# A change to a kernel

A Trainium2 kernel in raw Bass for eight cores. Each change is traced through the code before it is run; then its result is given, and at the end why.

## The inputs

From the reference program:

~~~python
D_MODEL = 1024
BATCH = 4
SEQ = 8192
DEPTH = 4
N_MIXERS = 2
EPS = 1e-6
CHUNK = 128
A_WIDTH = 2 * D_MODEL
A_GROUPS = 8
A_GROUP_DIM = A_WIDTH // A_GROUPS
B_WINDOWS = (2, 4, 8, 16)
B_GROUPS = len(B_WINDOWS)
B_WIDTH = D_MODEL
B_GROUP_DIM = B_WIDTH // B_GROUPS
D_FF = ((8 * D_MODEL + 3 * 256 - 1) // (3 * 256)) * 256
N_A_LAYERS = (DEPTH + 1) // 2
N_B_LAYERS = DEPTH // 2
kernel_name = 'hybrid_gmlp_pool_swiglu_trunk'
def setup_inputs(seed: int = 0) -> dict:
    key = jax.random.key(seed)
    ks = jax.random.split(key, 20)
    f32 = jnp.float32
    d = D_MODEL
    x = jax.random.normal(ks[0], (BATCH, SEQ, d), f32)
    a_w_in = jax.random.normal(ks[1], (N_A_LAYERS, d, 2 * A_WIDTH), f32) * d ** -0.5
    a_ln_g = 1.0 + 0.02 * jax.random.normal(ks[2], (N_A_LAYERS, A_WIDTH), f32)
    a_ln_b = 0.02 * jax.random.normal(ks[3], (N_A_LAYERS, A_WIDTH), f32)
    a_w_s = jnp.tril(jax.random.normal(ks[4], (N_A_LAYERS, A_GROUPS, CHUNK, CHUNK), f32) * CHUNK ** -0.5)
    a_b_s = 1.0 + 0.1 * jax.random.normal(ks[5], (N_A_LAYERS, A_GROUPS, CHUNK), f32)
    a_w_out = jax.random.normal(ks[6], (N_A_LAYERS, A_WIDTH, d), f32) * A_WIDTH ** -0.5
    b_w_in = jax.random.normal(ks[7], (N_B_LAYERS, d, B_WIDTH), f32) * d ** -0.5
    b_w_grp = jax.random.normal(ks[8], (N_B_LAYERS, B_GROUPS, B_GROUP_DIM, B_GROUP_DIM), f32) * B_GROUP_DIM ** -0.5
    b_scale = 1.0 + 0.1 * jax.random.normal(ks[9], (N_B_LAYERS, B_WIDTH), f32)
    b_w_out = jax.random.normal(ks[10], (N_B_LAYERS, B_WIDTH, d), f32) * B_WIDTH ** -0.5
    mix_pre_g = 1.0 + 0.02 * jax.random.normal(ks[11], (DEPTH, d), f32)
    mix_post_g = 1.0 + 0.02 * jax.random.normal(ks[12], (DEPTH, d), f32)
    ffn_pre_g = 1.0 + 0.02 * jax.random.normal(ks[13], (DEPTH, d), f32)
    ffn_post_g = 1.0 + 0.02 * jax.random.normal(ks[14], (DEPTH, d), f32)
    ffn_w_gate = jax.random.normal(ks[15], (DEPTH, d, D_FF), f32) * d ** -0.5
    ffn_w_up = jax.random.normal(ks[16], (DEPTH, d, D_FF), f32) * d ** -0.5
    ffn_w_down = jax.random.normal(ks[17], (DEPTH, D_FF, d), f32) * D_FF ** -0.5
    return {'x': x, 'a_w_in': a_w_in, 'a_ln_g': a_ln_g, 'a_ln_b': a_ln_b,
            'a_w_s': a_w_s, 'a_b_s': a_b_s, 'a_w_out': a_w_out,
            'b_w_in': b_w_in, 'b_w_grp': b_w_grp, 'b_scale': b_scale, 'b_w_out': b_w_out,
            'mix_pre_g': mix_pre_g, 'mix_post_g': mix_post_g,
            'ffn_pre_g': ffn_pre_g, 'ffn_post_g': ffn_post_g,
            'ffn_w_gate': ffn_w_gate, 'ffn_w_up': ffn_w_up, 'ffn_w_down': ffn_w_down}
~~~

## The kernel

This version passes the check below. Parts that the changes do not touch are left out, as marked.

~~~python
import numpy as np
import concourse.bass as bass
import concourse.mybir as mybir
from concourse.bass_utils import run_bass_kernel_spmd
F32 = mybir.dt.float32
BF16 = mybir.dt.bfloat16
I32 = mybir.dt.int32
AF = mybir.ActivationFunctionType
ALU = mybir.AluOpType
AX = mybir.AxisListType
NCORES = 8
# ... lines 12 to 19 stand in the diff
EPS = 1e-6
MAGIC = float(0x5F3759DF)
GC_LNG, GC_LNB, GC_BSC, GC_N = 0, 32, 64, 80
BASE = 16512
PIECE = 8192
W_BYTES = 135168
DN_OFF = NJP * PIECE
class Op:
    __slots__ = ("eng", "fn", "deps", "sig", "sigidx", "dsem", "dval", "pos", "gidx", "clk", "ckey")
    def __init__(self, eng, fn, dsem=None, dval=0):
        self.eng = eng
        self.fn = fn
        self.deps = []
        self.sig = False
        self.sigidx = 0
        self.dsem = dsem
        self.dval = dval
class Sched:
    ENGS = ("pe", "act", "dve", "pool", "sp")
    def __init__(self):
        self.ops = {e: [] for e in self.ENGS}
        self.res = {}
        self.dma_count = {}
        self.eclk = {e: {} for e in self.ENGS}
        self.gcount = 0
    def add(self, eng, fn, reads=(), writes=(), dsem=None, after=()):
        if dsem is not None:
            self.dma_count[dsem] = self.dma_count.get(dsem, 0) + 16
            op = Op(eng, fn, dsem, self.dma_count[dsem])
            op.ckey = ("dma", id(dsem))
# ... lines 50 to 57 left out
        res = self.res
# ... lines 59 to 88 left out
        rkey = op.ckey if op.dsem is None else (op.ckey, op.pos)
# ... lines 90 to 99 left out
    def emit(self, nc, engsem):
# ... lines 101 to 133 left out
        with nc.Block() as block:
# ... lines 135 to 147 left out
            def _(e):
                run("sp", e)
                for sem, cnt in self.dma_count.items():
                    e.wait_ge(sem, cnt)
def split_chunks(n):
    sizes = {0: [4] * (n // 4), 1: [4] * (n // 4 - 2) + [3] * 3, 2: [4] * (n // 4 - 1) + [3] * 2,
             3: [4] * (n // 4) + [3]}[n % 4]
    out = []
    c = 0
    for s in sizes:
        out.append(list(range(c, c + s)))
# ... lines 159 to 175 stand in the diff
    w_dn = dram("w_dn", [4, 128, NJ * D])
    w_av = dram("w_av", [2, 4, 128, 4096])
    w_au = dram("w_au", [2, 4, 128, 4096])
    w_ao = dram("w_ao", [2, 128, 16 * D])
    w_bi = dram("w_bi", [2, 128, KC * D])
    w_bo = dram("w_bo", [2, 128, KC * D])
    w_bg = dram("w_bg", [2, 128, 4 * 2 * 256])
    gains = dram("gains", [16, D])
    gvec_d = dram("gvec", [128, GC_N])
    wsT_d = dram("a_w_sT", [2, 128, 1024])
# ... lines 186 to 192 stand in the diff
            self.esz = 2 if dt == BF16 else 4
            self.off = off
            self.cols = cols
            self.t = nc.alloc_sbuf_tensor_at(name, [128, cols], dt, offset=BASE + off)
        def v(self, c0=0, n=None):
# ... lines 198 to 203 stand in the diff
            lo = self.off + c0 * self.esz
            hi = lo + n * self.esz
            return tuple(range(lo // KG, (hi + KG - 1) // KG))
    o = W_BYTES
    NXR, NHB, NST = 4, 2, 8
    XR = [Buf("XR%d" % i, o + i * 4096, 1024, F32) for i in range(NXR)]
    o += NXR * 4096
    HB = [Buf("HB%d" % i, o + i * 2048, 1024, BF16) for i in range(NHB)]
    o += NHB * 2048
    TMP = Buf("TMP", o, 1024, F32)
    MSA = [Buf("MSA%d" % i, o + i * 2048, 512, F32) for i in range(2)]
    o += 4096
    GPRE = Buf("GPRE", o, 1024, F32)
    o += 4096
    GPOST = Buf("GPOST", o, 1024, F32)
# ... lines 219 to 221 left out
    GREG = o
    G = Buf("G", GREG, NJ * T, BF16)
    SG = Buf("SG", GREG + 24576, 512, F32)
    XP = [Buf("XP%d" % i, GREG + i * 4096, 1024, F32) for i in range(2)]
    U = Buf("U", GREG + 8192, 16 * T, BF16)
    MSA.append(Buf("MSA2", GREG + 24576, 512, F32))
    NP = 3
    PL = [Buf("PL%d" % i, GREG + 12288 + i * 2048, 1024, BF16) for i in range(NP)]
    P = [Buf("P%d" % i, GREG + 12288 + (NP + i) * 2048, 1024, BF16) for i in range(NP)]
# ... lines 231 to 236 left out
    GV = Buf("GV", o, GC_N, F32)
# ... lines 238 to 240 left out
    ST = [Buf("ST%d" % i, o + i * 64, 16, F32) for i in range(NST)]
    o += NST * 64
    assert BASE + o <= 229344, o
    GU = [Buf("GU%d" % i, i * PIECE, 4096, BF16) for i in range(NJP)]
    DN = Buf("DN", DN_OFF, NJ * D, BF16)
    WV = [Buf("WV%d" % i, 16384 + i * PIECE, 4096, BF16) for i in range(4)]
    WU = [Buf("WU%d" % i, 49152 + i * PIECE, 4096, BF16) for i in range(4)]
    WO = Buf("WO", 81920, 16 * D, BF16)
    BIAS = Buf("BIAS", 0, 2048, F32)
    BSB = Buf("BSB", 4096, 1024, F32)
    WSM = Buf("WSM", 8192, 1024, BF16)
    WSA = [Buf("WSA%d" % i, b, 1024, F32) for i, b in enumerate((GREG + 16384, 10240))]
    GP0 = Buf("GP0", 10240, 1024, F32)
    MASK = Buf("MASK", 14336, 128, F32)
    V = [Buf("V%d" % i, 114688 + i * 4096, 2048, BF16) for i in range(4)]
    JV = Buf("JV", 131072, 2048, BF16)
    JK = Buf("JK", 131072, 1024, BF16)
    IDF = Buf("IDF", 131072, 128, F32)
# ... lines 259 to 265 stand in the diff
    engsem = {e: nc.alloc_semaphore("sem_" + e) for e in ("pe", "act", "dve", "pool")}
    sems = {}
    def sem(name):
        if name not in sems:
            sems[name] = nc.alloc_semaphore("s_" + name)
        return sems[name]
    def dma(q, name, out, in_, reads, writes, after=()):
        return S.add(q, lambda e: e.dma_start(out=out, in_=in_), reads, writes, dsem=sem(name), after=after)
    def mm(out, lhsT, rhs, start, stop, reads, writes):
        return S.add("pe", lambda e: e.matmul(out, lhsT=lhsT, rhs=rhs, start=start, stop=stop), reads, writes)
    def act(out, in_, func, reads, writes, scale=None, accum=None):
        kw = {}
        if scale is not None:
            kw["scale"] = scale
        if accum is not None:
            kw["accum_out"] = accum
        return S.add("act", lambda e: e.activation(out=out, in_=in_, func=func, **kw), reads, writes)
    def dve(fn, reads, writes):
        return S.add("dve", fn, reads, writes)
    def kb(b, n=1):
        return tuple(("ps", b + i) for i in range(n))
    def bank(b, n=512):
        return ps[:, b * 512:b * 512 + n]
    rot = {"b": 0, "st": 0, "hb": 0, "nhb": NHB}
# ... lines 290 to 293 left out
    def pair():
        if rot["b"] % 2:
            rot["b"] = (rot["b"] + 1) % 8
        b = rot["b"]
        rot["b"] = (b + 2) % 8
        return b
    def stat():
        rot["st"] = (rot["st"] + 1) % NST
        return rot["st"]
    def hbuf():
        rot["hb"] = (rot["hb"] + 1) % rot["nhb"]
        return rot["hb"]
# ... lines 306 to 321 stand in the diff
    def load_gain(buf, name, r, after=()):
        dma("sp", name, buf.v(), gains[r].partition_broadcast(128), (), buf.k(), after)
    last = {"pe": None, "t": 0, "tr": None, "wl": None}
    cnt = {"xp": len(first.chunks), "xr": 0, "pre": 0, "post": 0}
    def xp_load(after=()):
        q = cnt["xp"]
        if q >= len(pre_list):
            return
        cnt["xp"] = q + 1
        b = XP[q % 2]
        dma("sp", "xp%d" % (q % 2), b.v(), x_in[pre_list[q][1]], (), b.k(), after)
    def xr_load(after=()):
        q = cnt["xr"]
        if q >= len(post_list):
            return None
        cnt["xr"] = q + 1
        t, c = post_list[q]
# ... lines 339 to 345 stand in the diff
        dve(lambda e: e.tensor_scalar(out=x, in0=b.v(0, w), scalar1=EPS * 256.0, scalar2=None, op0=ALU.add), ks, ks)
        dve(lambda e: e.tensor_scalar(out=y.bitcast(I32), in0=x.bitcast(I32), scalar1=-0.5, scalar2=MAGIC,
                                      op0=ALU.mult, op1=ALU.add), ks, ks)
        for a in (3.0, 12.0):
            if w == 1:
                dve(lambda e: e.scalar_tensor_tensor(out=c, in0=y, scalar=y, in1=x, op0=ALU.mult, op1=ALU.mult),
                    ks, ks)
            else:
                dve(lambda e: e.tensor_tensor(out=c, in0=y, in1=y, op=ALU.mult), ks, ks)
# ... lines 355 to 369 stand in the diff
        t, c = pre_list[q]
        xb = XR[q] if t is first else XP[q % 2]
        hb = HB[hbuf()]
        s = stat()
        op = square(xb.v(), xb.k(), hb if t is first else JK, s, 0)
        rstd(s, 1)
        normed(xb, GP0, hb, s, 0)
        if t.idx > 1:
            o_, keys = hcols(t, t.chunks.index(c))
            S.add("sp", lambda e: e.dma_start_transpose(out=o_, in_=hb.v()), hb.k(), keys,
                  dsem=sem("tr%d_%d" % (t.idx % 2, t.chunks.index(c))))
        if t is not first:
            xp_load()
        return op, hb
    def tr0(t, ci, hb):
        o_, keys = hcols(t, ci)
        b = single()
        pb = bank(b).bitcast(BF16)
        for k in range(KC):
            p_, i_ = pb[:, k * 128:(k + 1) * 128], hb.v(k * 128, 128)
            S.add("pe", lambda e, p_=p_, i_=i_: e.transpose(p_, i_, IDN.v()), hb.k(k * 128, 128) + IDN.k(), kb(b))
        return act(o_, pb.rearrange("p (k t) -> p k t", k=KC), AF.Copy, kb(b), keys)
    hq = []
    def hload(i):
        if i - 1 < len(tiles):
            hall(tiles[i - 1])
        if i < len(tiles) and tiles[i].pidx > 0:
            for ci in range(len(tiles[i].chunks)):
# ... lines 398 to 405 stand in the diff
    def hstep():
        if hq:
            hone()
        if hq and hq[0][0].idx <= last["t"] + 1:
            hone()
    def hall(t):
        while hq and hq[0][0] is t:
            hone()
    pending = []
# ... lines 415 to 423 stand in the diff
    def flush():
        if not pending:
            return
        q, t, c = pending[0]
        s, i = stat(), hbuf()
        if t.pidx < npass - 1:
            square(XR[q % NXR].v(), XR[q % NXR].k(), JK if t.kind == "A" and not t.last else HBX[i], s, 0)
            rstd(s, 1)
        finish(s, 0, HBX[i], i)
    def post(b):
        q = cnt["post"]
# ... lines 435 to 456 stand in the diff
            load_gain(GPOST, "gpost", gain_row(t.pidx + 1, True))
        pending.append((q, t, c))
        if t.kind != "B" and not (t.kind == "A" and t.last):
            hstep()
    deferred = []
    todo = []
    def wload(name, buf, c0, n, ap, after=()):
        after = list(after) + ([last["tr"]] if last["tr"] is not None else [])
        last["wl"] = dma("pool", name, buf.v(c0, n), ap, (), buf.k(c0, n), after)
        return last["wl"]
    def ld_gu(l, jp, after=()):
        return wload("gu%d" % jp, GU[jp], 0, 4096, w_gu[l, jp], after)
    def ld_dn(l, q, after=()):
        n = min(4096, NJ * D - q * 4096)
        wload("dn%d" % q, DN, q * 4096, n, w_dn[l][:, q * 4096:q * 4096 + n], after)
    def ld_v(j, q, after=()):
        return wload("av%d" % q, WV[q], 0, 4096, w_av[j, q], after)
    def ld_u(j, q, after=()):
        return wload("au%d" % q, WU[q], 0, 4096, w_au[j, q], after)
    def ld_o(j, q, after=()):
        wload("ao%d" % q, WO, q * 4096, 4096, w_ao[j][:, q * 4096:(q + 1) * 4096], after)
    def ld_bi(j, q):
        wload("bi%d" % q, WBI, q * 4096, 4096, w_bi[j][:, q * 4096:(q + 1) * 4096])
    def ld_bo(j, q):
        wload("bo%d" % q, WBO, q * 4096, 4096, w_bo[j][:, q * 4096:(q + 1) * 4096])
    def ld_b(j, jp):
        if jp == 0:
            dma("sp", "wgf", WGF.v(), w_bg[j], (), WGF.k())
# ... lines 485 to 491 stand in the diff
        dma("sp", "ws", WSA[j].v(), wsT_d[j], (), WSA[j].k())
        dma("sp", "mask", MASK.v(), maskT_d, (), MASK.k())
    def ld_bs(j):
# ... lines 495 to 505 stand in the diff
            deferred.pop(0)()
    def run_todo(op):
        if todo:
            todo.pop(0)([op])
    def tile_f(t):
        last["t"] = t.idx
        rot["nhb"] = NHB
        l, n, h = t.layer, t.n, t.h
        np_ = next_pass(t) if t.last else None
        order = list(range(NJ))
        if t.i == 0 and passes[t.pidx - 1][0] == "A":
            order = list(range(4, 8)) + list(range(0, 4)) + list(range(8, NJ))
        hall(t)
        for jn, j in enumerate(order):
            jp, jj = divmod(j, 2)
            b = pair()
# ... lines 522 to 533 stand in the diff
                        ld_ws(np_[1] // 2)
                        ld_bs(np_[1] // 2)
                    elif 2 <= jp < 6:
                        ld_v(np_[1] // 2, jp - 2)
                else:
                    ld_b(np_[1] // 2, jp)
            if jn == 2 and not deferred:
                flush()
            if jn % 2 == 1:
                run_todo(pe)
                run_deferred()
        hload(t.idx + 2)
# ... lines 546 to 553 stand in the diff
            post(b)
    def setup_ws(j):
        dve(lambda e: e.tensor_tensor(
            out=WSM.v().rearrange("p (g t) -> p g t", g=8), in0=WSA[j].v().rearrange("p (g t) -> p g t", g=8),
            in1=MASK.v().unsqueeze(1).broadcast_to([128, 8, 128]), op=ALU.mult), WSA[j].k() + MASK.k(), WSM.k())
    def setup_bias(j):
        b = pair()
        for hf in range(2):
            mm(bank(b + hf), ONE.v(), WSM.v(hf * 512, 512), True, True, ONE.k() + WSM.k(hf * 512, 512), kb(b + hf))
        for fc in range(16):
            g = fc // 2
            dve(lambda e, fc=fc, g=g: e.scalar_tensor_tensor(
                out=BIAS.v(fc * 128, 128), in0=ps[:, b * 512 + g * 128:b * 512 + (g + 1) * 128],
                scalar=GV.v(GC_LNB + j * 16 + fc, 1), in1=BSB.v(g * 128, 128), op0=ALU.mult, op1=ALU.add),
                kb(b, 2) + GV.k() + BSB.k(g * 128, 128), BIAS.k(fc * 128, 128))
    def ln_v(lo, hi):
        n = hi - lo
        kr = tuple(("ln", i) for ci in range(lo, hi) for i in (4 * ci, 4 * ci + 1, 4 * ci + 2, 4 * ci + 3, 16 + ci))
        ks = tuple(("lnc", ci) for ci in range(lo, hi))
# ... lines 573 to 576 left out
        op(lambda e: e.tensor_reduce(out=c(20), in_=LN.v(4 * lo, 4 * n).rearrange("p (c v) -> p c v", v=4),
                                     axis=AX.X, op=ALU.add), kr)
        op(lambda e: e.tensor_scalar(out=c(20), in0=c(20), scalar1=1.0 / 2048.0, scalar2=None, op0=ALU.mult))
        op(lambda e: e.scalar_tensor_tensor(out=c(24), in0=c(20), scalar=256.0, in1=c(20), op0=ALU.mult,
                                            op1=ALU.mult))
        op(lambda e: e.scalar_tensor_tensor(out=c(28), in0=c(16), scalar=256.0 / 2048.0, in1=c(24), op0=ALU.mult,
                                            op1=ALU.subtract), kr)
        op(lambda e: e.tensor_scalar(out=c(28), in0=c(28), scalar1=0.0, scalar2=EPS * 256.0, op0=ALU.max,
                                     op1=ALU.add))
        op(lambda e: e.tensor_scalar(out=c(32).bitcast(I32), in0=c(28).bitcast(I32), scalar1=-0.5, scalar2=MAGIC,
                                     op0=ALU.mult, op1=ALU.add))
        for a in (3.0, 12.0):
            op(lambda e: e.tensor_tensor(out=c(36), in0=c(32), in1=c(32), op=ALU.mult))
            op(lambda e: e.tensor_tensor(out=c(36), in0=c(36), in1=c(28), op=ALU.mult))
            op(lambda e, a=a: e.scalar_tensor_tensor(out=c(32), in0=c(36), scalar=a, in1=c(32), op0=ALU.subtract,
                                                     op1=ALU.mult, reverse0=True))
        for i in range(lo, hi):
            dve(lambda e, i=i: e.tensor_scalar(out=V[i].v(), in0=V[i].v(), scalar1=LN.v(20 + i, 1),
# ... lines 595 to 602 stand in the diff
        nch = len(t.chunks)
        np_ = next_pass(t) if t.last else None
        npre = len(tiles[t.idx + 1].chunks) if t.pidx == 0 and not t.last else 0
        hall(t)
        if t.i == 0 and t.idx:
            setup_ws(j)
        def v_block(ci, vb):
            b = single()
            for k in range(KC):
                mm(bank(b), h.v(k * T + ci * 128, 128), WV[vb].v(k * 512, 512), k == 0, k == KC - 1,
                   h.k(k * T + ci * 128, 128) + WV[vb].k(k * 512, 512), kb(b))
            return act(V[ci].v(vb * 512, 512), bank(b), AF.Gelu, kb(b),
                       V[ci].k(vb * 512, 512) + (("ln", ci * 4 + vb),), accum=LN.v(ci * 4 + vb, 1))
        def v_square(ci):
            act(JV.v(), V[ci].v(), AF.Square, V[ci].k(), JV.k() + (("ln", 16 + ci),), accum=LN.v(16 + ci, 1))
        if t.idx == 0:
            hb = [pre0()[1]]
            for vb in range(4):
                for ci in range(nch):
                    if vb == 0:
                        if ci > 0 and ci + 1 < nch:
                            hb.append(pre0()[1])
                        tr0(t, ci, hb[ci])
                        if ci == 0:
                            hb.append(pre0()[1])
# ... lines 628 to 633 stand in the diff
            ln_v(0, nch)
        else:
            npl = len(prev.chunks) if prev is not None else 0
            done = 0
            share = {0: (0,) * nch, 3: (1, 2) + (0,) * (nch - 2), 4: (1, 2, 1) + (0,) * (nch - 3)}[npre]
            if t.idx == 1:
                share = (0, 1, 2, 1)
            for ci in range(nch):
# ... lines 642 to 644 left out
                if prev is None:
# ... lines 646 to 650 left out
                want = ((ci + 1) * npl) // nch
                if t.idx == 1 and ci < nch - 1:
                    want = max(0, ci - 1)
                while done < want:
                    b = out_a(prev, done)
                    done += 1
                    if done == want:
                        if ci == nch - 2:
                            ln_v(0, nch - 1)
                        elif ci == nch - 1:
                            ln_v(nch - 1, nch)
# ... lines 662 to 664 left out
            if prev is None:
                ln_v(0, nch)
# ... lines 667 to 669 left out
        def sp(fc):
            g = fc // 2
            b = single()
            for ci in range(nch):
# ... lines 674 to 688 stand in the diff
            ub, uq = divmod(fc, 4)
# ... lines 690 to 698 stand in the diff
            if fc == 2 and prev is not None:
                flush()
            if t.idx == 0:
                if fc in (7, 9):
                    hb1.append(pre0()[1])
                if fc in (2, 4, 11, 13):
                    ci = (2, 4, 11, 13).index(fc)
                    tr0(tiles[1], ci, hb1[ci])
                if fc == 10:
                    load_gain(GPOST, "gpost", gain_row(0, True))
                    load_gain(GPRE, "gpre", gain_row(1, False))
            if np_ is not None and fc == 3:
                ld_gu(np_[1], 6)
        while nsp < 16:
            sp(nsp)
# ... lines 714 to 728 left out
        for ci in range(nch):
            deferred.append(lambda ci=ci: last_out(ci))
    def setup_g(j):
        for g in range(4):
            for eb in range(2):
                c0 = (g * 2 + eb) * 256
# ... lines 735 to 737 left out
    def setup_w2():
        for d in range(8):
            g, db = divmod(d, 2)
            b = pair()
            for eb in range(2):
                c0 = (g * 2 + eb) * 256 + db * 128
                for hf in range(2):
                    r0 = (g * 2 + eb) * D + hf * 512
                    mm(bank(b + hf), WGT.v(c0, 128), WBO.v(r0, 512), eb == 0, eb == 1,
                       WGT.k(c0, 128) + WBO.k(r0, 512), kb(b + hf))
            o_, i_ = W2.v(d * D, D), bank(b, 1024)
            if d % 2:
                act(o_, i_, AF.Copy, kb(b, 2), W2.k(d * D, D))
            else:
                dve(lambda e, o_=o_, i_=i_: e.tensor_copy(out=o_, in_=i_), kb(b, 2), W2.k(d * D, D))
    def out_b(c):
        pl = PL[c % NP]
        return project(lambda k: pl.v(k * 128, 128), lambda k: pl.k(k * 128, 128), KC,
                       lambda k, hf: W2.v(k * D + hf * 512, 512), lambda k, hf: W2.k(k * D + hf * 512, 512))
    def tile_b(t):
        last["t"] = t.idx
        j, h = t.layer // 2, t.h
        np_ = next_pass(t)
        hall(t)
        if t.i == 0:
            rot["nhb"] = len(HBX)
            setup_g(j)
# ... lines 765 to 776 stand in the diff
                    for q in (7, 8):
# ... lines 778 to 802 stand in the diff
        deferred.append(lambda c=c: post(out_b(c)))
        ld_gu(np_[1], 6)
        todo.append(lambda a: None)
        def rest(a):
            for q in (9, 10):
# ... lines 808 to 810 left out
        todo.append(rest)
    wl = []
    def first_loads(vs):
        for _ in range(2):
            xp_load([vs[1]])
        dma("sp", "ws", WSA[0].v(), wsT_d[0], (), WSA[0].k(), [vs[2]])
        dma("sp", "mask", MASK.v(), maskT_d, (), MASK.k())
# ... lines 818 to 823 stand in the diff
    dma("sp", "idn", IDF.v(), ident_d, (), IDF.k())
    dve(lambda e: e.tensor_copy(out=IDN.v(), in_=IDF.v()), IDF.k(), IDN.k())
    gate = xr_load()
    for _ in range(2):
        xr_load()
    for hf in range(2):
        wload("av0h%d" % hf, WV[0], hf * 2048, 2048, w_av[0, 0][:, hf * 2048:(hf + 1) * 2048], [gate])
# ... lines 831 to 835 left out
    last["wl"] = None
    for t in tiles:
        prev = tiles[t.idx - 1] if t.i > 0 else None
        if t.kind == "A":
            tile_a(t, prev)
        elif t.kind == "F":
# ... lines 842 to 844 left out
    flush()
    S.emit(nc, engsem)
    return nc
def _host_consts():
# ... lines 849 to 864 stand in the diff
    return np.ascontiguousarray(w.reshape(n, 128, -1).transpose(1, 0, 2)).reshape(128, -1)
_NC_CACHE = {}
def _get_nc():
    if "nc" not in _NC_CACHE:
        _NC_CACHE["nc"] = build_nc()
    return _NC_CACHE["nc"]
# ... lines 871 to 877 stand in the diff
        gv[:, GC_LNB + j * 16:GC_LNB + j * 16 + 16] = _cols(np.asarray(a_ln_b[j], f))
        gv[:, GC_BSC + j * 8:GC_BSC + j * 8 + 8] = _cols(np.asarray(b_scale[j], f))
    gains = np.concatenate([np.asarray(a, f) for a in (mix_pre_g, mix_post_g, ffn_pre_g, ffn_post_g)], 0)
    wsT = np.ascontiguousarray(np.transpose(np.asarray(a_w_s, f), (0, 3, 1, 2))).reshape(2, 128, 1024)
    bs = np.ascontiguousarray(np.asarray(a_b_s, f)).reshape(2, 1024)
    gu = np.stack([np.asarray(ffn_w_gate, f).reshape(4, KC, 128, NJP, 256),
                   np.asarray(ffn_w_up, f).reshape(4, KC, 128, NJP, 256)], 0)
    w_gu = np.ascontiguousarray(gu.transpose(1, 4, 3, 0, 2, 5)).reshape(4, NJP, 128, 4096)
    w_dn = np.stack([_rows(np.asarray(ffn_w_down[l], f), NJ) for l in range(4)])
    ain = np.asarray(a_w_in, f).reshape(2, KC, 128, 8, 512).transpose(0, 3, 2, 1, 4)
    w_au = np.ascontiguousarray(ain[:, 0:4]).reshape(2, 4, 128, 4096)
    w_av = np.ascontiguousarray(ain[:, 4:8]).reshape(2, 4, 128, 4096)
    w_ao = np.stack([_rows(np.asarray(a_w_out[j], f), 16) for j in range(2)])
    w_bi = np.stack([_rows(np.asarray(b_w_in[j], f), KC) for j in range(2)])
    w_bo = np.stack([_rows(np.asarray(b_w_out[j], f), KC) for j in range(2)])
    bg = np.asarray(b_w_grp, f).reshape(2, 4, 256, 2, 128)
    w_bg = np.ascontiguousarray(bg.transpose(0, 4, 1, 3, 2)).reshape(2, 128, 2048)
# ... lines 895 to 908 stand in the diff
        in_maps.append(m)
    return in_maps
def kernel(**inputs):
    inputs = {k: np.asarray(v) for k, v in inputs.items()}
    x = inputs["x"].astype(np.float32, copy=False)
    B, Sq, _ = x.shape
    in_maps = _make_in_maps(**inputs)
    nc = _get_nc()
    res = run_bass_kernel_spmd(nc, in_maps, core_ids=list(range(NCORES)))
# ... lines 918 to 924 stand in the diff
~~~

## The check

Each version is built for the chip and then run in the instruction-level simulator with its race detector on. The run must end, and the outputs must be finite and agree with the reference within bounds. A version can fail by a data race, a semaphore race, a deadlock, NaN or inf, wrong values, a read of memory that it has not written, or a refusal by the build. The simulator fills memory that was never written with NaN and refuses most reads of bytes that still belong to an earlier tile.

## Change 1, to the kernel above

~~~diff
--- before.py
+++ after.py
@@ -12,8 +12,10 @@
 D = 1024
 KC = 8
 T = 512
-NCHUNK = 33
-SKIP = 31
+NOWN = 32
+NHALO = 2
+NCHUNK = NOWN + NHALO
+TH = 16
 DFF = 2816
 NJ = DFF // 128
 NJP = NJ // 2
@@ -159,17 +161,20 @@
         c += s
     return out
 class Tile_:
-    def __init__(self, pidx, kind, layer, i, chunks, last):
+    def __init__(self, pidx, kind, layer, i, chunks, last, thin):
         self.pidx, self.kind, self.layer, self.i = pidx, kind, layer, i
-        self.chunks, self.last = chunks, last
-        self.n = len(chunks) * 128
+        self.chunks, self.last, self.thin = chunks, last, thin
+        self.c0 = 128 - TH if thin else 0
+        self.n = len(chunks) * 128 - self.c0
+    def part(self, ci):
+        return (128 - TH, TH) if self.thin and ci == 0 else (0, 128)
 def build_nc():
     nc = bass.Bass("TRN2", target_bir_lowering=False)
     S = Sched()
     def dram(name, shape, dt=F32, kind="ExternalInput"):
         return nc.dram_tensor(name, list(shape), dt, kind=kind).ap()
     x_in = dram("x_in", [NCHUNK, 128, D])
-    y_out = dram("y_out", [NCHUNK, 128, D], kind="ExternalOutput")
+    y_out = dram("y_out", [NOWN, 128, D], kind="ExternalOutput")
     xs = nc.dram_tensor("xs", [NCHUNK, 128, D], F32).ap()
     hs = nc.dram_tensor("hs", [NCHUNK, 128, D], BF16).ap()
     w_gu = dram("w_gu", [4, NJP, 128, 4096])
@@ -186,7 +191,7 @@
     bs_d = dram("a_b_s", [2, 1024])
     maskT_d = dram("maskT", [128, 128])
     ident_d = dram("ident", [128, 128])
-    pm_d = dram("poolm", [128, 3 * 512])
+    pm_d = dram("poolm", [128, 1280])
     KG = 256
     class Buf:
         def __init__(self, name, off, cols, dt):
@@ -198,6 +203,8 @@
             if n is None:
                 n = self.cols - c0
             return self.t[:, c0:c0 + n]
+        def p(self, rows):
+            return self.t[0:rows, :]
         def k(self, c0=0, n=None):
             if n is None:
                 n = self.cols - c0
@@ -259,7 +266,7 @@
     WGF = Buf("WGF", 0, 2048, F32)
     WGT = Buf("WGT", 8192, 2048, BF16)
     WBO = Buf("WBO", 12288, KC * D, BF16)
-    PM = Buf("PM", 49152, 3 * 512, BF16)
+    PM = Buf("PM", 49152, 1280, BF16)
     WBI = Buf("WBI", 57344, KC * D, BF16)
     W2 = Buf("W2", 73728, KC * D, BF16)
     ps = nc.alloc_psum_tensor("ps", [128, 4096], F32)
@@ -306,16 +313,21 @@
     passes = [("A", 0), ("F", 0), ("B", 1), ("F", 1), ("A", 2), ("F", 2), ("B", 3), ("F", 3)]
     npass = len(passes)
     tiles = []
+    begin = (0, 0, 0, 1, 1, 1, 1, 2)
+    part = (True, True, True, False, True, True, True, False)
     for pidx, (kind, layer) in enumerate(passes):
-        cs = split_chunks(NCHUNK)
+        cs = split_chunks(NCHUNK - begin[pidx])
         for i, c in enumerate(cs):
-            tiles.append(Tile_(pidx, kind, layer, i, c, i == len(cs) - 1))
+            tiles.append(Tile_(pidx, kind, layer, i, [x + begin[pidx] for x in c], i == len(cs) - 1,
+                               part[pidx] and i == 0))
     for i, t in enumerate(tiles):
         t.idx = i
         t.h = H[i % 2]
     first = tiles[0]
     pre_list = [(t, c) for t in tiles for c in t.chunks if t.pidx == 0]
-    post_list = [(t, c) for t in tiles for c in t.chunks]
+    post_list = [(t, c) for t in tiles for ci, c in enumerate(t.chunks) if not (t.kind == "B" and t.thin and ci == 0)]
+    def rows(t, c):
+        return t.part(t.chunks.index(c))
     def gain_row(pidx, post):
         kind, layer = passes[pidx][0], passes[pidx][1]
         return (8 if kind == "F" else 0) + (4 if post else 0) + layer
@@ -339,7 +351,8 @@
         b = XR[q % NXR]
         if t.pidx == 0:
             return dma("sp", "xr%d" % (q % NXR), b.v(), x_in[c], (), b.k(), after)
-        return dma("sp", "xr%d" % (q % NXR), b.v(), xs[c], (("xs", c),), b.k(), after)
+        r0, rn = rows(t, c)
+        return dma("sp", "xr%d" % (q % NXR), b.p(rn), xs[c][r0:r0 + rn], (("xs", c),), b.k(), after)
     def rstd(s, w):
         b, ks = ST[s], (("st", s),)
         x, y, c = b.v(2, w), b.v(4, w), b.v(6, w)
@@ -355,15 +368,17 @@
                 dve(lambda e: e.tensor_tensor(out=c, in0=c, in1=x, op=ALU.mult), ks, ks)
             dve(lambda e, a=a: e.scalar_tensor_tensor(out=y, in0=c, scalar=a, in1=y, op0=ALU.subtract,
                                                       op1=ALU.mult, reverse0=True), ks, ks)
-    def square(src, keys, junk, s, col):
-        return act(junk.v(), src, AF.Square, keys, junk.k() + (("st", s),), scale=0.5, accum=ST[s].v(col, 1))
-    def normed(xb, gain, hb, s, col):
-        r = ST[s].v(4 + col, 1)
-        dve(lambda e: e.scalar_tensor_tensor(out=hb.v(), in0=xb.v(), scalar=r, in1=gain.v(), op0=ALU.mult,
+    def square(src, keys, junk, s, col, rn=128):
+        return act(junk.p(rn), src, AF.Square, keys, junk.k() + (("st", s),), scale=0.5,
+                   accum=ST[s].p(rn)[:, col:col + 1])
+    def normed(xb, gain, hb, s, col, rn=128):
+        r = ST[s].p(rn)[:, 4 + col:5 + col]
+        dve(lambda e: e.scalar_tensor_tensor(out=hb.p(rn), in0=xb.p(rn), scalar=r, in1=gain.p(rn), op0=ALU.mult,
                                              op1=ALU.mult), xb.k() + gain.k() + (("st", s),), hb.k())
-    def hcols(t, ci):
-        o_ = t.h.v().rearrange("p (k t) -> p k t", k=KC)[:, :, ci * 128:(ci + 1) * 128]
-        return o_, tuple(x for k in range(KC) for x in t.h.k(k * T + ci * 128, 128))
+    def hcols(t, ci, r0=0, rn=128):
+        c0 = ci * 128 + r0
+        o_ = t.h.v().rearrange("p (k t) -> p k t", k=KC)[:, :, c0:c0 + rn]
+        return o_, tuple(x for k in range(KC) for x in t.h.k(k * T + c0, rn))
     def pre0():
         q = cnt["pre"]
         cnt["pre"] = q + 1
@@ -398,8 +413,9 @@
                 hq.append((tiles[i], ci))
     def hone():
         t, ci = hq.pop(0)
-        o_, keys = hcols(t, ci)
-        in_ = hs[t.chunks[ci]]
+        r0, rn = t.part(ci) if t.kind != "A" else (0, 128)
+        o_, keys = hcols(t, ci, r0, rn)
+        in_ = hs[t.chunks[ci]][r0:r0 + rn]
         last["tr"] = S.add("sp", lambda e: e.dma_start_transpose(out=o_, in_=in_), (("hs", t.chunks[ci]),), keys,
                            dsem=sem("hl%d_%d" % (t.idx % 2, ci)),
                            after=[last["wl"]] if last["wl"] is not None else [])
@@ -415,9 +431,10 @@
     def finish(s, col, hb, i):
         q, t, c = pending.pop(0)
         xb = XR[q % NXR]
+        r0, rn = rows(t, c)
         if t.pidx < npass - 1:
-            normed(xb, GPRE, hb, s, col)
-            dma("sp", "hs%d" % i, hs[c], hb.v(), hb.k(), (("hs", c),))
+            normed(xb, GPRE, hb, s, col, rn)
+            dma("sp", "hs%d" % i, hs[c][r0:r0 + rn], hb.p(rn), hb.k(), (("hs", c),))
         xr_load()
         if q + 1 < len(post_list) and post_list[q + 1][0].pidx != t.pidx and t.pidx + 2 < npass:
             load_gain(GPRE, "gpre", gain_row(t.pidx + 2, False))
@@ -435,22 +452,25 @@
         cnt["post"] = q + 1
         t, c = post_list[q]
         xb, s, i = XR[q % NXR], stat(), hbuf()
-        pv = bank(b, 1024)
+        r0, rn = rows(t, c)
+        pv = ps[0:rn, b * 512:b * 512 + 1024]
         two = bool(pending) and pending[0][1].pidx < npass - 1
         jk = JK if t.kind == "A" and not t.last else HBX[i]
-        square(pv, kb(b, 2), jk, s, 0)
+        square(pv, kb(b, 2), jk, s, 0, rn)
         if two:
             o_ = XR[pending[0][0] % NXR]
-            square(o_.v(), o_.k(), jk, s, 1)
+            ro = rows(*pending[0][1:])[1]
+            square(o_.p(ro), o_.k(), jk, s, 1, ro)
         rstd(s, 2 if two else 1)
-        r = ST[s].v(4, 1)
-        dve(lambda e: e.scalar_tensor_tensor(out=TMP.v(), in0=pv, scalar=r, in1=GPOST.v(), op0=ALU.mult,
+        r = ST[s].p(rn)[:, 4:5]
+        dve(lambda e: e.scalar_tensor_tensor(out=TMP.p(rn), in0=pv, scalar=r, in1=GPOST.p(rn), op0=ALU.mult,
                                              op1=ALU.mult), kb(b, 2) + GPOST.k() + (("st", s),), TMP.k())
-        dve(lambda e: e.tensor_tensor(out=xb.v(), in0=TMP.v(), in1=xb.v(), op=ALU.add), TMP.k() + xb.k(), xb.k())
+        dve(lambda e: e.tensor_tensor(out=xb.p(rn), in0=TMP.p(rn), in1=xb.p(rn), op=ALU.add), TMP.k() + xb.k(),
+            xb.k())
         if t.pidx == npass - 1:
-            dma("sp", "st%d" % (q % NXR), y_out[c], xb.v(), xb.k(), ())
+            dma("sp", "st%d" % (q % NXR), y_out[c - NHALO], xb.v(), xb.k(), ())
         else:
-            dma("sp", "st%d" % (q % NXR), xs[c], xb.v(), xb.k(), (("xs", c),))
+            dma("sp", "st%d" % (q % NXR), xs[c][r0:r0 + rn], xb.p(rn), xb.k(), (("xs", c),))
         if pending:
             finish(s, 1, HBX[i], i)
         if q + 1 < len(post_list) and post_list[q + 1][0].pidx != t.pidx:
@@ -485,7 +505,7 @@
         elif jp in (4, 5):
             ld_bo(j, jp - 4)
         elif jp == 7:
-            wload("pm", PM, 0, 1536, pm_d)
+            wload("pm", PM, 0, 1280, pm_d)
         elif jp in (8, 9):
             ld_bi(j, jp - 8)
     def ld_ws(j):
@@ -495,11 +515,11 @@
         dma("sp", "bs", BSB.v(), bs_d[j].partition_broadcast(128), (), BSB.k())
     def next_pass(t):
         return passes[t.pidx + 1] if t.pidx + 1 < npass else None
-    def project(lhs, lkeys, nk, rhs, rkeys):
+    def project(lhs, lkeys, nk, rhs, rkeys, rn=128):
         b = pair()
         for k in range(nk):
             for hf in range(2):
-                last["pe"] = mm(bank(b + hf), lhs(k), rhs(k, hf), k == 0, k == nk - 1, lkeys(k) + rkeys(k, hf), kb(b + hf))
+                last["pe"] = mm(bank(b + hf)[0:rn, :], lhs(k), rhs(k, hf), k == 0, k == nk - 1, lkeys(k) + rkeys(k, hf), kb(b + hf))
         return b
     def run_deferred():
         if deferred:
@@ -522,12 +542,12 @@
             for hf in range(2):
                 for k in range(KC):
                     c0 = hf * 2048 + k * 256 + jj * 128
-                    pe = mm(bank(b + hf, n), GU[jp].v(c0, 128), h.v(k * T, n), k == 0, k == KC - 1,
-                            GU[jp].k(c0, 128) + h.k(k * T, n), kb(b + hf))
+                    pe = mm(bank(b + hf, n), GU[jp].v(c0, 128), h.v(k * T + t.c0, n), k == 0, k == KC - 1,
+                            GU[jp].k(c0, 128) + h.k(k * T + t.c0, n), kb(b + hf))
             act(SG.v(0, n), bank(b, n), AF.Silu, kb(b), SG.k(0, n))
-            o_, a_, s_ = G.v(j * T, n), bank(b + 1, n), SG.v(0, n)
+            o_, a_, s_ = G.v(j * T + t.c0, n), bank(b + 1, n), SG.v(0, n)
             dve(lambda e, o_=o_, a_=a_, s_=s_: e.tensor_tensor(out=o_, in0=a_, in1=s_, op=ALU.mult),
-                kb(b + 1) + SG.k(0, n), G.k(j * T, n))
+                kb(b + 1) + SG.k(0, n), G.k(j * T + t.c0, n))
             if np_ is not None and jj == 1:
                 if np_[0] == "A":
                     if jp == 1:
@@ -546,8 +566,10 @@
         if np_ is not None and np_[0] == "A":
             hall(tiles[t.idx + 2])
         for ci in range(len(t.chunks)):
-            b = project(lambda k: G.v(k * T + ci * 128, 128), lambda k: G.k(k * T + ci * 128, 128), NJ,
-                        lambda k, hf: DN.v(k * D + hf * 512, 512), lambda k, hf: DN.k(k * D + hf * 512, 512))
+            r0, rn = t.part(ci)
+            cc = ci * 128 + r0
+            b = project(lambda k: G.v(k * T + cc, rn), lambda k: G.k(k * T + cc, rn), NJ,
+                        lambda k, hf: DN.v(k * D + hf * 512, 512), lambda k, hf: DN.k(k * D + hf * 512, 512), rn)
             if np_ is not None and np_[0] == "A":
                 for q in range(4 * ci // 3, min(4, 4 * (ci + 1) // 3)):
                     ld_u(np_[1] // 2, q, [last["pe"]])
@@ -595,8 +617,10 @@
                                                scalar2=LN.v(32 + i, 1), op0=ALU.subtract, op1=ALU.mult),
                 V[i].k() + ks, V[i].k())
     def out_a(t, ci):
-        return project(lambda k: U.v(k * T + ci * 128, 128), lambda k: U.k(k * T + ci * 128, 128), 16,
-                       lambda k, hf: WO.v(k * D + hf * 512, 512), lambda k, hf: WO.k(k * D + hf * 512, 512))
+        r0, rn = t.part(ci)
+        cc = ci * 128 + r0
+        return project(lambda k: U.v(k * T + cc, rn), lambda k: U.k(k * T + cc, rn), 16,
+                       lambda k, hf: WO.v(k * D + hf * 512, 512), lambda k, hf: WO.k(k * D + hf * 512, 512), rn)
     def tile_a(t, prev):
         last["t"] = t.idx
         j, n, h = t.layer // 2, t.n, t.h
@@ -628,6 +652,8 @@
                     op = v_block(ci, vb)
                     if vb == 3:
                         v_square(ci)
+            r0, rn = t.part(0)
+            dma("sp", "xr0", XR[0].p(rn), x_in[0][r0:r0 + rn], (), XR[0].k())
             hb1 = [pre0()[1] for _ in range(2)]
             setup_ws(j)
             setup_bias(j)
@@ -674,15 +700,16 @@
                 mm(bank(b)[:, ci * 128:(ci + 1) * 128], V[ci].v(fc * 128, 128), WSM.v(g * 128, 128), True, True,
                    V[ci].k(fc * 128, 128) + WSM.k(g * 128, 128), kb(b))
             m = MSA[fc % 3]
-            o3 = m.v(0, n).rearrange("p (c t) -> p c t", c=nch)
-            a3 = bank(b, n).rearrange("p (c t) -> p c t", c=nch)
+            nf = nch * 128
+            o3 = m.v(0, nf).rearrange("p (c t) -> p c t", c=nch)
+            a3 = bank(b, nf).rearrange("p (c t) -> p c t", c=nch)
             b3 = BIAS.v(fc * 128, 128).unsqueeze(1).broadcast_to([128, nch, 128])
             dve(lambda e: e.scalar_tensor_tensor(out=o3, in0=a3, scalar=GV.v(GC_LNG + j * 16 + fc, 1), in1=b3,
                                                  op0=ALU.mult, op1=ALU.add),
-                kb(b) + GV.k() + BIAS.k(fc * 128, 128), m.k(0, n))
-            u = U.v(fc * T, n)
-            dve(lambda e: e.tensor_tensor(out=u, in0=m.v(0, n), in1=u, op=ALU.mult),
-                m.k(0, n) + U.k(fc * T, n), U.k(fc * T, n))
+                kb(b) + GV.k() + BIAS.k(fc * 128, 128), m.k(0, nf))
+            u = U.v(fc * T + t.c0, n)
+            dve(lambda e: e.tensor_tensor(out=u, in0=m.v(t.c0, n), in1=u, op=ALU.mult),
+                m.k(0, nf) + U.k(fc * T + t.c0, n), U.k(fc * T + t.c0, n))
         lag = 8 if t.i == 0 else 3 if nch == 4 else 5
         nsp = 0
         for fc in range(16):
@@ -690,9 +717,9 @@
             b = single()
             for k in range(KC):
                 c0 = k * 512 + uq * 128
-                mm(bank(b, n), WU[ub].v(c0, 128), h.v(k * T, n), k == 0, k == KC - 1,
-                   WU[ub].k(c0, 128) + h.k(k * T, n), kb(b))
-            op = act(U.v(fc * T, n), bank(b, n), AF.Gelu, kb(b), U.k(fc * T, n))
+                mm(bank(b, n), WU[ub].v(c0, 128), h.v(k * T + t.c0, n), k == 0, k == KC - 1,
+                   WU[ub].k(c0, 128) + h.k(k * T + t.c0, n), kb(b))
+            op = act(U.v(fc * T + t.c0, n), bank(b, n), AF.Gelu, kb(b), U.k(fc * T + t.c0, n))
             while nsp <= fc - lag or (nsp < fc and nsp < 16 - (15 - fc) * 2 - 2):
                 sp(nsp)
                 nsp += 1
@@ -765,12 +792,12 @@
             wl.extend([lambda a, q=q: ld_dn(np_[1], q, a) for q in range(3)])
             wl.extend([lambda a, q=q: ld_gu(np_[1], q, a) for q in range(6)])
         for ci, c in enumerate(t.chunks):
-            b = pair()
-            for k in range(KC):
-                for hf in range(2):
-                    mm(bank(b + hf), h.v(k * T + ci * 128, 128), WBI.v(k * D + hf * 512, 512), k == 0, k == KC - 1,
-                       h.k(k * T + ci * 128, 128) + WBI.k(k * D + hf * 512, 512), kb(b + hf))
-            op = act(P[c % NP].v(), bank(b, 1024), AF.Copy, kb(b, 2), P[c % NP].k())
+            r0, rn = t.part(ci)
+            cc = ci * 128 + r0
+            pos = c - begin[t.pidx] - 1
+            b = project(lambda k: h.v(k * T + cc, rn), lambda k: h.k(k * T + cc, rn), KC,
+                        lambda k, hf: WBI.v(k * D + hf * 512, 512), lambda k, hf: WBI.k(k * D + hf * 512, 512), rn)
+            op = act(P[c % NP].p(rn), ps[0:rn, b * 512:b * 512 + 1024], AF.Copy, kb(b, 2), P[c % NP].k())
             if ci == len(t.chunks) - 1:
                 hload(t.idx + 2)
                 if t.last:
@@ -778,25 +805,30 @@
                         ld_gu(np_[1], q)
             if ci == 0:
                 hall(tiles[t.idx + 1])
-            if c == 0:
+            if pos < 0:
+                continue
+            if pos == 0:
                 flush()
-            elif c == 1:
+            elif pos == 1:
                 setup_w2()
-            if c > 0:
+            if pos > 0:
                 post(out_b(c - 1))
-            if wl and (ci == 1 or c == 2):
+            if wl and (ci == 1 or pos == 1):
                 wl.pop(0)([op])
             b = pair()
-            pm = 1024 if c == 0 else 0
+            pm, pq = (640, 1152) if c == NHALO else (0, 512)
             pc, pp = P[c % NP], P[(c - 1) % NP]
+            np_rows = TH if pos == 0 else 128
+            if pos == 0:
+                pq += 64
             for fc in range(8):
                 g = fc // 2
                 o_ = ps[:, b * 512 + fc * 128:b * 512 + (fc + 1) * 128]
-                mm(o_, pc.v(fc * 128, 128), PM.v(pm + g * 128, 128), True, c == 0,
+                mm(o_, pc.v(fc * 128, 128), PM.v(pm + g * 128, 128), True, False,
                    pc.k(fc * 128, 128) + PM.k(), kb(b + fc // 4))
-                if c > 0:
-                    mm(o_[:, 0:16], pp.v(fc * 128, 128), PM.v(512 + g * 128, 16), False, True,
-                       pp.k(fc * 128, 128) + PM.k(), kb(b + fc // 4))
+                mm(o_[:, 0:16], pp.p(np_rows)[:, fc * 128:(fc + 1) * 128],
+                   PM.p(np_rows)[:, pq + g * 16:pq + (g + 1) * 16], False, True,
+                   pp.k(fc * 128, 128) + PM.k(), kb(b + fc // 4))
             act(PL[c % NP].v(), bank(b, 1024), AF.Copy, kb(b, 2), PL[c % NP].k())
         if not t.last:
             return
@@ -818,6 +850,8 @@
         dma("sp", "gv", GV.v(), gvec_d, (), GV.k())
         ld_bs(0)
     dve(lambda e: e.memset(ONE.v(), 1.0), (), ONE.k())
+    for i in range(NST):
+        dve(lambda e, i=i: e.memset(ST[i].v(), 1.0), (), (("st", i),))
     act(JV.v(1024, 1), ONE.v(0, 1), AF.Square, ONE.k(), JV.k(1024, 1))
     xr_load()
     load_gain(GP0, "gp0", gain_row(0, False))
@@ -849,16 +883,22 @@
     s = np.arange(128)[:, None]
     t = np.arange(128)[None, :]
     maskT = (s <= t).astype(np.float32)
-    wins = (2, 4, 8, 16)
-    pm = np.zeros((3, 128, 4, 128), np.float32)
-    for g, w in enumerate(wins):
-        band = ((s <= t) & (s > t - w)).astype(np.float32)
-        pm[0, :, g, :] = band / w - np.eye(128, dtype=np.float32)
-        bandp = ((s - 128) > (t - w)).astype(np.float32)
-        pm[1, :, g, :] = bandp / w
-        cnt = np.minimum(t + 1, w).astype(np.float32)
-        pm[2, :, g, :] = band / cnt - np.eye(128, dtype=np.float32)
-    return maskT, pm.reshape(3, 128, 512)
+    pms = []
+    for first in (True, False):
+        pm = np.zeros((128, 1280), np.float32)
+        for g, w in enumerate((2, 4, 8, 16)):
+            band = ((s <= t) & (s > t - w)).astype(np.float32)
+            prev = ((s - 128) > (t - w)).astype(np.float32)[:, :16] / w
+            cnt = np.minimum(t + 1, w).astype(np.float32)
+            pm[:, g * 128:(g + 1) * 128] = band / w - np.eye(128, dtype=np.float32)
+            pm[:, 512 + g * 16:528 + g * 16] = prev
+            pm[:TH, 576 + g * 16:592 + g * 16] = prev[128 - TH:]
+            pm[:, 640 + g * 128:768 + g * 128] = band / (cnt if first else w) - np.eye(128, dtype=np.float32)
+            if not first:
+                pm[:, 1152 + g * 16:1168 + g * 16] = prev
+                pm[:TH, 1216 + g * 16:1232 + g * 16] = prev[128 - TH:]
+        pms.append(pm)
+    return maskT, pms
 def _cols(v):
     return np.ascontiguousarray(v.reshape(-1, 128).T)
 def _rows(w, n):
@@ -871,7 +911,7 @@
 def _make_in_maps(x, a_w_in, a_ln_g, a_ln_b, a_w_s, a_b_s, a_w_out, b_w_in, b_w_grp, b_scale, b_w_out,
                   mix_pre_g, mix_post_g, ffn_pre_g, ffn_post_g, ffn_w_gate, ffn_w_up, ffn_w_down):
     f = np.float32
-    maskT, pm = _host_consts()
+    maskT, pms = _host_consts()
     gv = np.zeros((128, GC_N), f)
     for j in range(2):
         gv[:, GC_LNG + j * 16:GC_LNG + j * 16 + 16] = _cols(np.asarray(a_ln_g[j], f))
@@ -895,14 +935,12 @@
     shared = {"w_gu": w_gu, "w_dn": w_dn, "w_av": w_av, "w_au": w_au, "w_ao": w_ao, "w_bi": w_bi, "w_bo": w_bo,
               "w_bg": w_bg, "gains": gains, "gvec": gv, "a_w_sT": wsT, "a_b_s": bs, "maskT": maskT,
               "ident": np.eye(128, dtype=f)}
-    pm_mid = pm.copy()
-    pm_mid[2] = pm_mid[0]
-    pms = [np.ascontiguousarray(np.transpose(a[[0, 1, 2]], (1, 0, 2))).reshape(128, 1536) for a in (pm, pm_mid)]
     in_maps = []
     for core in range(NCORES):
         b, half = core // 2, core % 2
-        start = half * SKIP * 128
-        xw = np.ascontiguousarray(x[b, start:start + NCHUNK * 128, :])
+        xw = np.zeros((NCHUNK * 128, D), f)
+        lo = (half * NOWN - NHALO) * 128
+        xw[max(-lo, 0):] = x[b, max(lo, 0):lo + NCHUNK * 128, :]
         m = dict(shared)
         m["x_in"] = xw.reshape(NCHUNK, 128, D)
         m["poolm"] = pms[half]
@@ -918,7 +956,6 @@
     out = np.empty((B, Sq, D), np.float32)
     for core in range(NCORES):
         b, half = core // 2, core % 2
-        y = res.results[core]["y_out"].reshape(NCHUNK * 128, D)
-        lo = NCHUNK * 128 if half else 0
-        out[b, lo:lo + (NCHUNK - 2 * half) * 128, :] = y[2 * half * 128:]
+        y = res.results[core]["y_out"].reshape(NOWN * 128, D)
+        out[b, half * NOWN * 128:(half + 1) * NOWN * 128, :] = y
     return out
~~~

### Trace

1. Hunks in order.
 - Constants: NOWN=32, NHALO=2, NCHUNK=34, TH=16.
 - `Tile_`: `thin`, `c0`=112 when thin, `n` reduced by 112, `part(ci)`.
 - `y_out` holds 32 chunks; `poolm` and PM hold 1280 columns; `Buf.p(rows)` takes partitions 0..rows-1.
 - Pass table: `begin`, `part`; `post_list` drops the thin B chunk.
 - `xr_load`, `square`, `normed`, `hcols`, `hone`, `finish`, `post`, `project` gain row counts.
 - `tile_f`, `out_a`, `tile_a` use `t.c0`; XR[0] is reloaded on semaphore `xr0`.
 - `tile_b`: `pos`, new PM offsets, a 16-row previous block, moved `setup_w2`.
 - ST is memset to 1.0. Host: two pool matrices, zero-padded input, output gather.

2. Tiling. `split_chunks(34)` gives seven 4s and two 3s (28+6=34); 33 gives six 4s and three 3s; 32 gives eight 4s. So passes 0-2 cover chunks 0..33, passes 3-6 cover 1..33, pass 7 covers 2..33. Every first tile has four chunks, so a thin tile has n=512-112=400. In A0 `npre` is 4 or 3, and `share` has both keys. `(1,2,1,0)`, `(1,2,0,0)` and `(1,2,0)` sum to 4, 3 and 3. Closed.

3. Are the needed rows computed? B uses windows up to 16, so it needs 15 earlier rows; TH=16 covers them. A0 computes V over all of chunk 0 (the mix runs within a chunk) but u and the output only for rows 112..127. F0 does those rows, and B1 projects them to P[0]. B1 posts chunks 1..33, F1 is full, A2 loads `hs[1]` in full through `t.kind != "A" else (0, 128)`, F2 and B3 are thin on chunk 1, F3 does 2..33 and stores `y_out[c - NHALO]`, indices 0..31. The halo is sufficient.

4. DRAM reads of unwritten rows? A0 writes `xs[0][112:128]` and `hs[0][112:128]`; F0's `xr_load` and `hone` read those rows. F0 writes them again, and B1's `hone` reads only `hs[0][112:128]`. The thin B chunk has no `post_list` entry, so no residual is loaded for it. F1 reads `xs[1..33]`, written in full by B1. A2's thin residual reads 16 rows of `xs[1]`, and its h reads all of `hs[1]`, both written in full by F1. B3 reads chunks 2..33 in full plus 16 rows of `hs[1]`. No unwritten row is read.

5. XR[0]. `pre0` needs 128 rows of chunk 0 in XR[0], while the thin post needs rows 112..127 in partitions 0..15. The new `dma("sp", "xr0", XR[0].p(rn), x_in[0][r0:r0 + rn], (), XR[0].k())` does that. Could it overtake the `pre0` reads? It declares `XR[0].k()` as written, and both reads declare those keys earlier. The readers waited for 16 on `xr0`; the reload makes 32 and is issued only after them, so no two increments compete for one wait. The first post happens in tile 1, after the reload was added. Closed.

6. The transpose `dma_start_transpose` with in_ [16,1024] and out [128,8,16]. The Trainium skill, in its DMA page, asks for a 2-byte dtype, a partition dimension that is a multiple of 16 and 32-byte SBUF alignment. 16 rows satisfy the second. The start column 112 is at byte 224 = 7·32, each k block steps 1024 bytes, and a run is 32 bytes. H's base is in a left-out line, but the passing full transposes into the same buffers need the same alignment of it. The legal path stands.

7. Thin h, U and G. F0 and F2 leave h columns 0..111 stale. `h.v(k * T + t.c0, n)` covers 112..511; G is written at `j * T + t.c0`, and `out` reads cc=112 with 16 columns, then 128, 256, 384. In A, `v_block` reads all 128 columns of the full load. `sp` fills the bank and m over nf=512, then multiplies m.v(112,400) with U at 112. `out_a` starts at 112. PSUM use is 400 columns in one bank. Every read has a writer.

8. Statistics. `square` with rn=16 writes 16 partitions of ST[s], but `rstd` reads 128. Could the rest be NaN? `for i in range(NST)` memsets all 16 columns of every ST under key `("st", i)` before the first square; later leftovers are finite. `normed` and the TMP operation use only `.p(rn)`. The second column has its own count `ro`, so a thin pending chunk beside a full one works. `flush` keeps a full XR read; the flushes at jn==2, fc==2 and pos==0 come after a full last chunk is pending. No hole.

9. `project` with rn=16: lhsT is [128,16], output `bank(b+hf)[0:16, :]`, partitions 0..15, one quadrant. The readers take `ps[0:rn, ...]`. Legal, with bank keys unchanged.

10. Pool matmuls. First trip of B1: c=0, pos=-1, P[0] partitions 0..15 written, `continue`. c=1: pos=0, flush, pm=0, pq=512+64=576, `pp.p(16)` against `PM.p(16)`, host rows `prev[112:]`. Row i of P[0] is row 112+i. c=2: pos=1, pm=640, pq=1152. B3's c=2 has pos=0, so pq=1216, 64 columns, ending at 1280. Columns g*16..g*16+15 fit. Middle c=10 uses 0 and 512. The 16-row read never touches unwritten partitions of P.

11. Accumulation flags: `start=True` over 128 columns clears the bank's bits, then the next matmul adds to 16 columns immediately. The next fc clears bits again, but fc's group is already complete; the Trainium skill's PSUM page says that only bits are cleared, not data. Values survive.

12. Sequence start for half 0. Halo input is zero; sums are zero and `rstd` sees EPS*256, so outputs are finite. gelu(0)=0 makes u zero even though BIAS is not, and silu(0)·0=0. Chunks 0 and 1 stay zero; chunk 2 uses band/cnt and a zero previous block. For half 1, columns 640.. repeat band/w and 1152.. hold `prev`. Input slices: half 0 fills 4096 rows after 256 zeros; half 1 takes 3840..8191, 4352 rows. Correct.

13. Weight queue in `tile_b`. The first pop is now at c=1 (ci==1), before `setup_w2` at pos==1. Does it overwrite WBO (12288..28672) or WGT? The printed entries begin with `ld_dn` q=0..2, whose region starts at 90112, beyond W2's end (73728+16384=90112). GU pieces follow from tile 2 on, with keys tracked. Pops: nine at ci==1 plus one, ten for the nine printed entries. `ld_gu(np_[1], 6)` over PM (49152..51712) comes after the last pool matmul. PL[1] exists when `post(out_b(1))` runs at c=2.

14. Post count in B1: c=2..33 post 32 chunks and the deferred one makes 33, the entries kept. B3: c=3..33 posts 31 plus one, 32. Order matches. F0 posts 34, F3 posts 32. The h of F3's first two tiles is queued by B3's tiles; chunks 2..9 were written long before.

15. Weighing. No fault was found. The riskiest new access is the 128-partition read of ST after a 16-partition accumulation, closed by the memset loop; the next is the 16-row transpose, closed by its 16-multiple and 32-byte alignment. Remaining doubt lies with left-out lines using `n` or chunk numbers. The forecast is a pass.

Verdict before the run: it passes the check (chance of passing: 85 in 100).

### Result

The version passed the check. It also gave the right result on a Trainium2 chip.

## Why change 1 passed

A near version read memory that it had not written, or went out of bounds:

~~~text
RuntimeError: Attempt to read data for sbuf tensor ST5_80 (id: 43) accessed memory that's partially uninitialized
~~~

From that version to this one:

~~~diff
--- before.py
+++ after.py
@@ -851,4 +851,6 @@
         ld_bs(0)
     dve(lambda e: e.memset(ONE.v(), 1.0), (), ONE.k())
+    for i in range(NST):
+        dve(lambda e, i=i: e.memset(ST[i].v(), 1.0), (), (("st", i),))
     act(JV.v(1024, 1), ONE.v(0, 1), AF.Square, ONE.k(), JV.k(1024, 1))
     xr_load()
~~~

The change could most easily have broken in the statistics. For a thin chunk `accum=ST[s].p(rn)[:, col:col + 1]` writes only partitions 0..15, while `rstd` still reads `b.v(0, w)` on all 128. `dve(lambda e, i=i: e.memset(ST[i].v(), 1.0), (), (("st", i),))` fills all eight slots beforehand.

The near version lacks only that loop, and its run stopped at `ST5_80` as "partially uninitialized". The message names the tensor, not the column or the reader. The column is likely 1. By the printed calls, eight `pre0` calls in tile 0 have already filled column 0 of slots 1..7 and 0 on 128 partitions. Column 1 is first written when `post` squares the pending thin chunk with `ro` = 16, and `rstd(s, 2 if two else 1)` then reads both columns in full.

The rule that decides is the checker's, shown in the message: a VectorE read of an SBUF tensor must not touch unwritten bytes. The surplus lanes are never used, since `normed` and the TMP operation take `.p(rn)`. On a chip the near version would therefore likely be harmless (not run). The kernel before the change accumulated on 128 partitions everywhere, which protected the same `rstd` reads.

The trace in hindsight. The forecast was right. Step 8 decided it: it set the 16-partition accumulation against the 128-partition `rstd` read, named the separate count `ro`, and closed both with the memset loop. The near run confirms that this loop was needed. Two details slip without consequence: step 1 says that `out_a` uses `t.c0`, but it takes its rows from `t.part(ci)`, and step 2 leaves out that `npre` is 0 in the last A0 tile, for which `share` also has a key.

Step 6 rested on the left-out base of the H buffers. Step 15 left a doubt over left-out lines that use `n` or chunk numbers. The simulator pass settles these for the check, and the chip run gave the right result as well.

To carry over. When a change narrows a producer to fewer partitions, look for consumers of the same small buffer that still read all 128, column by column, and find the write that fills the other lanes before the first such read.
